# A change to a kernel

A Trainium2 kernel in Tile. Each change is traced through the code before it is run; then its result is given, and at the end why.

## The inputs

From the reference program:

~~~python
D_MODEL = 1024
BATCH = 1
SEQ = 1024
DEPTH = 1
CHUNK = 64
BAND_CHUNKS = 9
ATTN_HEADS = 8
HEAD_DIM = 64
ATTN_WIDTH = ATTN_HEADS * HEAD_DIM
POOL_WINDOWS = (2, 4, 8, 16)
POOL_GROUPS = len(POOL_WINDOWS)
POOL_WIDTH = D_MODEL // 2
POOL_GROUP_DIM = POOL_WIDTH // POOL_GROUPS
MAX_REL_DIST = 256
N_REL = 2 * MAX_REL_DIST + 1
D_FF = 2816
CONV_WIDTH = 3
N_BRANCH = 2
IN_WIDTH = 3 * ATTN_WIDTH + POOL_WIDTH + N_BRANCH * D_MODEL
EPS = 1e-6
kernel_name = "hybrid_chunk_attn_pool_sandwich"
_drawn_inputs = setup_inputs
def setup_inputs(seed: int = 0) -> dict:
    key = jax.random.key(seed)
    ks = jax.random.split(key, 20)
    f32 = jnp.float32
    def nrm(k, shape, s):
        return jax.random.normal(k, shape, f32) * s
    return {
        "x": jax.random.normal(ks[0], (BATCH, SEQ, D_MODEL), f32),
        "norm_mix_pre": 1.0 + nrm(ks[1], (DEPTH, D_MODEL), 0.05),
        "w_in": nrm(ks[2], (DEPTH, D_MODEL, IN_WIDTH), D_MODEL ** -0.5),
        "b_gate": nrm(ks[3], (DEPTH, N_BRANCH * D_MODEL), 0.01),
        "rel_bias": nrm(ks[4], (DEPTH, ATTN_HEADS, N_REL), 0.1),
        "w_attn_out": nrm(ks[5], (DEPTH, ATTN_WIDTH, D_MODEL), ATTN_WIDTH ** -0.5),
        "w_pool_group": nrm(ks[6], (DEPTH, POOL_GROUPS, POOL_GROUP_DIM, POOL_GROUP_DIM), POOL_GROUP_DIM ** -0.5),
        "pool_scale": 1.0 + nrm(ks[7], (DEPTH, POOL_WIDTH), 0.1),
        "w_pool_out": nrm(ks[8], (DEPTH, POOL_WIDTH, D_MODEL), POOL_WIDTH ** -0.5),
        "w_o": nrm(ks[9], (DEPTH, D_MODEL, D_MODEL), D_MODEL ** -0.5),
        "norm_mix_post": 1.0 + nrm(ks[10], (DEPTH, D_MODEL), 0.05),
        "norm_ffn_pre": 1.0 + nrm(ks[11], (DEPTH, D_MODEL), 0.05),
        "w_up": nrm(ks[12], (DEPTH, D_MODEL, 2 * D_FF), D_MODEL ** -0.5),
        "conv_w": nrm(ks[13], (DEPTH, CONV_WIDTH, 2 * D_FF), CONV_WIDTH ** -0.5),
        "conv_b": nrm(ks[14], (DEPTH, 2 * D_FF), 0.01),
        "w_down": nrm(ks[15], (DEPTH, D_FF, D_MODEL), D_FF ** -0.5),
        "norm_ffn_post": 1.0 + nrm(ks[16], (DEPTH, D_MODEL), 0.05),
    }
def setup_inputs(seed=0):
    import zlib
    import numpy as np
    out = dict(_drawn_inputs(seed))
    spreads = {}
    factors = {'b_gate': 8.0, 'rel_bias': 6.42, 'conv_b': 7.049}
    for name, (base, spread) in spreads.items():
        noise = np.random.default_rng([zlib.crc32(name.encode()), seed]).standard_normal(out[name].shape)
        drawn = base * np.exp(spread * noise) if base else spread * noise
        out[name] = __import__('jax').numpy.asarray(drawn.astype(out[name].dtype))
    for name, factor in factors.items():
        out[name] = (out[name] * factor).astype(out[name].dtype)
    return out
~~~

## The kernel

This version passes the check below. Parts that the changes do not touch are left out, as marked.

~~~python
from contextlib import ExitStack
import numpy as np
import concourse.bass as bass
import concourse.tile as tile
from concourse import mybir
from concourse._compat import with_exitstack
from concourse.masks import make_identity
F32 = mybir.dt.float32
F32R = mybir.dt.float32r
AF = mybir.ActivationFunctionType
ALU = mybir.AluOpType
PSUM = bass.MemoryType.PSUM
DRAM = bass.MemoryType.DRAM
P = 128
S = 1024
D = 1024
H = 8
DH = 64
DFF = 2816
NG = DFF // P
POOL_WINDOWS = (2, 4, 8, 16)
EPS = 1e-6
C_GPRE = 0
C_BGATE = 8
C_PSCALE = 24
C_CB = 28
C_CW = 72
C_INV = 204
NCOL = 220
IN_PAIRS = (
# ... lines 31 to 36 left out
def trunk(ctx, tc, xq, xn, w_in, cols, bias, w_ao, w_pg, w_po, w_o, gpost, w_up, w_dn, out):
    nc = tc.nc
    A, V, G = nc.scalar, nc.vector, nc.gpsimd
    def pool(st, name, bufs, **kw):
        if kw.get("space") is not DRAM:
            kw["reuse_waits"] = "tile"
        return st.enter_context(tc.tile_pool(name=name, bufs=bufs, **kw))
    const = pool(ctx, "const", 1)
    rawp = pool(ctx, "rawp", 6)
    wsp = pool(ctx, "wsp", 4)
    dram = ctx.enter_context(tc.tile_pool(name="dram", bufs=1, space=DRAM))
    q_d = dram.tile([4, 2, P, S], F32, name="q_d")
    k_d = dram.tile([4, 2, P, S], F32, name="k_d")
    v_d = dram.tile([4, 2, P, 1024], F32, name="v_d")
    u_d = dram.tile([4, P, S], F32, name="u_d")
    sig_d = dram.tile([16, P, S], F32, name="sig_d")
    mx_d = dram.tile([4, 2, P, S], F32, name="mx_d")
    tb_d = dram.tile([8, P, S], F32, name="tb_d")
    x1_d = dram.tile([8, P, D], F32, name="x1_d")
    g_d = dram.tile([NG, 2, P, S], F32, name="g_d")
    cv = const.tile([P, NCOL], F32, name="cv")
    ident = const.tile([P, P], F32, name="ident")
    def raw_tile(name):
        return rawp.tile([P, 2048], F32, tag="raw", name=name)
    def split(hi, lo, src, eng=None):
        A.copy(hi, src)
        (eng or V).tensor_tensor(lo, src, hi.bitcast(F32), ALU.subtract)
    def mm3(ps, wh, wl, xh, xl, start, stop):
        n = len(wh)
        for i in range(n):
            for p, (a, b) in enumerate(((wh, xh), (wh, xl), (wl, xh))):
                nc.tensor.matmul(
                    ps, a[i], b[i],
                    start=start and i == 0 and p == 0,
                    stop=stop and i == n - 1 and p == 2,
                    skip_group_check=True,
                )
    def split_w(src, name, eng=None):
        wh = wsp.tile([P, 4, P], F32R, tag="wh", name=f"wh_{name}")
        wl = wsp.tile([P, 4, P], F32R, tag="wl", name=f"wl_{name}")
        split(wh, wl, src, eng)
        return wh, wl
    def half_product(raw, X, psp, name, t, evict):
        w = raw.rearrange("p (f q k c) -> p f q k c", f=2, q=2, k=4)
        acc = [psp.tile([P, 512], F32, tag="XY"[t], name=f"{name}_{f}{t}") for f in range(2)]
        for i in range(2):
            for f in range(2):
                wh, wl = split_w(w[:, f, i], f"{name}_{t}{i}{f}")
                th, tl = X[i, t]
                mm3(acc[f], [wh[:, k] for k in range(4)], [wl[:, k] for k in range(4)],
                    [th[:, k] for k in range(4)], [tl[:, k] for k in range(4)], i == 0, i == 1)
        for f in range(2):
            evict(f, t, acc[f], None)
    def operands(tp, q):
        T, X = {}, {}
        def sp(name, src, tag=None):
            tag = tag or name
            hi = tp.tile([P, 4, 512], F32R, tag=f"{tag}h", name=f"{name}h")
            lo = tp.tile([P, 4, 512], F32R, tag=f"{tag}l", name=f"{name}l")
            for c in range(2):
                split(hi[:, 2 * c:2 * c + 2], lo[:, 2 * c:2 * c + 2], src[:, 2 * c:2 * c + 2])
            T[name] = (hi, lo)
            return hi, lo
        def sub(o, a, b, eng):
            for c in range(2):
                s = slice(2 * c, 2 * c + 2)
                eng.tensor_tensor(o[:, s], a[:, s], b[:, s], ALU.subtract)
        b11, b12, b21, b22 = q[0, 0], q[0, 1], q[1, 0], q[1, 1]
        def quadrant(i, j):
            X[i, j] = sp(f"B{i + 1}{j + 1}", q[i, j], "T4" if (i, j) == (0, 1) else None)
        def rest():
            sub(b11, b12, b11, V)
            sp("T1", b11)
            sub(b12, b22, b12, V)
            sub(b11, b22, b11, V)
            sp("T2", b11)
            sp("T3", b12)
            sub(b21, b21, b11, V)
            sp("T4", b21)
            return T
        return X, quadrant, rest
    def strassen(raw, T, psp, tmp, name, evict):
        w = raw.rearrange("p (f q k c) -> p f q k c", f=2, q=2, k=4)
        w11, w12, w21, w22 = w[:, 0, 0], w[:, 0, 1], w[:, 1, 0], w[:, 1, 1]
        def st(n):
            return tmp.tile([P, 4, P], F32, tag="S", name=f"{n}_{name}", bufs=4)
        def pt(n):
            return tmp.tile([P, 512], F32, tag="pp", name=f"{n}_{name}", bufs=6)
        s1, s2, s3, s4 = st("s1"), st("s2"), st("s3"), st("s4")
        G.tensor_tensor(s1, w21, w22, ALU.add)
        G.tensor_tensor(s2, s1, w11, ALU.subtract)
        G.tensor_tensor(s4, w12, s2, ALU.subtract)
        G.tensor_tensor(s3, w11, w21, ALU.subtract)
        X = psp.tile([P, 512], F32, tag="X", name=f"X_{name}")
        Y = psp.tile([P, 512], F32, tag="Y", name=f"Y_{name}")
        Z = psp.tile([P, 512], F32, tag="Z", name=f"Z_{name}")
        def prod(ps, wsrc, tn, start, n):
            wh, wl = split_w(wsrc, f"{n}_{name}")
            th, tl = T[tn]
            mm3(ps, [wh[:, i] for i in range(4)], [wl[:, i] for i in range(4)],
                [th[:, i] for i in range(4)], [tl[:, i] for i in range(4)], start, True)
        p1, p5, u2 = pt("p1"), pt("p5"), pt("u2")
        prod(X, w11, "B11", True, "1")
        A.copy(p1, X)
        prod(Y, s1, "T1", True, "5")
        A.copy(p5, Y)
        prod(X, s2, "T2", False, "6")
        A.copy(u2, X)
        prod(Y, s4, "B22", False, "3")
        evict(0, 1, Y, u2)
        prod(X, s3, "T3", False, "7")
        evict(1, 1, X, p5)
        prod(Z, w12, "B21", True, "2")
        evict(0, 0, Z, p1)
        prod(X, w22, "T4", False, "4")
        evict(1, 0, X, None)
    def rstd_of(r, ssq, tmp, n):
        v = tmp.tile([P, n], F32, tag="rs_v", name="rs_v")
        s = tmp.tile([P, n], F32, tag="rs_s", name="rs_s")
        a = tmp.tile([P, n], F32, tag="rs_a", name="rs_a")
        V.tensor_scalar(v, ssq, 1.0 / D, EPS, ALU.mult, ALU.add)
        A.activation(s, v, AF.Sqrt)
        V.reciprocal(r, s)
        if n == 1:
            V.scalar_tensor_tensor(a, r, r, v, ALU.mult, ALU.mult)
        else:
            V.tensor_tensor(a, r, r, ALU.mult)
            V.tensor_tensor(a, a, v, ALU.mult)
        V.tensor_scalar(a, a, -0.5, 1.5, ALU.mult, ALU.add)
        V.tensor_tensor(r, r, a, ALU.mult)
    with ExitStack() as ph:
        Tp = pool(ph, "Tp1", 1)
        tmp = pool(ph, "tmp1", 2)
        psp = pool(ph, "ps1", 2, space=PSUM)
        raws = {}
        def load_win(pi):
            raws[pi] = raw_tile(f"win{pi}")
            nc.sync.dma_start(raws[pi], w_in[pi])
        q = {}
        nc.sync.dma_start(cv, cols)
        for ij in ((0, 0), (0, 1), (1, 0), (1, 1)):
            t = raw_tile("xq")
            q[ij] = t.rearrange("p (k n) -> p k n", k=4)
            nc.sync.dma_start(t, xq[ij[0], ij[1]])
            if ij == (0, 0):
                load_win(0)
        load_win(1)
        make_identity(nc, ident)
        ones = const.tile([P, 1], F32, name="ones")
        G.memset(ones, 1.0)
        zeros = const.tile([P, 8], F32, name="zeros")
        G.memset(zeros, 0.0)
        def half_tile(name):
            return tmp.tile([P, 512], F32, tag="pp", bufs=6, name=name)
        def out_tile(f, dt=F32):
            return tmp.tile([P, 512], dt, tag="hl", bufs=4, name=f)
        ssq = psp.tile([P, 512], F32, tag="m", name="ssq")
        nc.tensor.matmul(ssq[:, 0:8], ident, zeros, start=True, stop=False, skip_group_check=True)
        X, quadrant, rest = operands(Tp, q)
        for i, j in ((0, 0), (0, 1), (1, 0), (1, 1)):
            t = q[i, j]
            for k in range(4):
                sq = half_tile("sq")
                A.activation(sq, t[:, k], AF.Square)
                for b in range(4):
                    nc.tensor.matmul(ssq[:, 4 * j + b:4 * j + b + 1], sq[:, b * P:(b + 1) * P], ones,
                                     start=False, stop=i == 1 and j == 1 and k == 3 and b == 3,
                                     skip_group_check=True)
                c = C_GPRE + 4 * i + k
                V.tensor_scalar(t[:, k], t[:, k], cv[:, c:c + 1], None, ALU.mult)
            quadrant(i, j)
        r8 = tmp.tile([P, 8], F32, tag="r8", name="r8")
        rstd_of(r8, ssq[:, 0:8], tmp, 8)
        rstd_b = tmp.tile([P, S], F32, tag="rstd_b", name="rstd_b", bufs=1)
        for j in range(2):
            rb = half_tile("rb").rearrange("p (b c) -> p b c", b=4)
            V.tensor_copy(rb, r8[:, 4 * j:4 * j + 4].unsqueeze(2).to_broadcast([P, 4, P]))
            rps = psp.tile([P, 512], F32, tag="m", name="rps")
            for b in range(4):
                nc.tensor.matmul(rps[:, b * P:(b + 1) * P], rb[:, b], ident, start=True, stop=True)
            A.copy(rstd_b[:, 512 * j:512 * j + 512], rps)
        def store_split(hd, ld, src):
            hi, lo = out_tile("hi", F32R), out_tile("lo", F32R)
            split(hi, lo, src)
            nc.sync.dma_start(hd, hi.bitcast(F32))
            nc.sync.dma_start(ld, lo.bitcast(F32))
        def evict_in(fb):
            def evict(f, t, ps, add):
                b = fb[f]
                s = slice(512 * t, 512 * t + 512)
                d = half_tile(f"d{b}_{t}")
                src = ps
                if add is not None:
                    V.tensor_tensor(d, ps, add, ALU.add)
                    src = d
                if b < 4:
                    V.scalar_tensor_tensor(d, src, DH ** -0.5, rstd_b[:, s], ALU.mult, ALU.mult)
                    store_split(q_d[b, 0][:, s], q_d[b, 1][:, s], d)
                    return
                V.tensor_tensor(d, src, rstd_b[:, s], ALU.mult)
                if b < 8:
                    store_split(k_d[b - 4, 0][:, s], k_d[b - 4, 1][:, s], d)
                elif b < 12:
                    pv = psp.tile([P, 512], F32, tag="m", name="vps")
                    for i in range(4):
                        nc.tensor.transpose(pv[:, i * P:(i + 1) * P], d[:, i * P:(i + 1) * P], ident)
                    pv = pv.rearrange("p (k h d) -> p k h d", k=4, h=2)
                    vt = tmp.tile([P, 4, 2, 2, DH], F32R, tag="o", bufs=3, name="vt")
                    split(vt[:, :, :, 0, :], vt[:, :, :, 1, :], pv)
                    nc.sync.dma_start(v_d[b - 8, t], vt.bitcast(F32).rearrange("p k h a d -> p (k h a d)"))
                elif b < 16:
                    nc.sync.dma_start(u_d[b - 12][:, s], d)
                else:
                    c = C_BGATE + b - 16
                    A.activation(d, d, AF.Sigmoid, bias=cv[:, c:c + 1])
                    nc.sync.dma_start(sig_d[b - 16][:, s], d)
            return evict
        def pooled_load(m):
            u = tmp.tile([P, S], F32, tag="o", name=f"u{m}", bufs=3)
            nc.sync.dma_start(u, u_d[m])
            return u
        def pooled_path(m, u):
            w = POOL_WINDOWS[m]
            src = u
            step = 1
            while step < w:
                dst = tmp.tile([P, S], F32, tag="o", bufs=3, name=f"pl{m}_{step}")
                V.tensor_copy(dst[:, :step], src[:, :step])
                V.tensor_tensor(dst[:, step:], src[:, step:], src[:, :S - step], ALU.add)
                src = dst
                step *= 2
            e = w - 1
            V.tensor_tensor(src[:, :e], src[:, :e], cv[:, C_INV:C_INV + e], ALU.mult)
            V.tensor_tensor(src[:, :e], src[:, :e], u[:, :e], ALU.subtract)
            V.scalar_tensor_tensor(src[:, e:], src[:, e:], 1.0 / w, u[:, e:], ALU.mult, ALU.subtract)
            wg = tmp.tile([P, P], F32, tag="S", bufs=4, name=f"wg{m}")
            nc.sync.dma_start(wg, w_pg[m])
            wgh = wsp.tile([P, P], F32R, tag="wh", name=f"wgh{m}")
            wgl = wsp.tile([P, P], F32R, tag="wl", name=f"wgl{m}")
            split(wgh, wgl, wg)
            for j in range(2):
                s = slice(512 * j, 512 * j + 512)
                ph_ = wsp.tile([P, 512], F32R, tag="wh", name=f"pdh{m}")
                pl_ = wsp.tile([P, 512], F32R, tag="wl", name=f"pdl{m}")
                split(ph_, pl_, src[:, s])
                ps = psp.tile([P, 512], F32, tag="m", name=f"mxp{m}")
                mm3(ps, [wgh], [wgl], [ph_], [pl_], True, True)
                mo = half_tile(f"mo{m}")
                A.activation(mo, ps, AF.Identity, scale=cv[:, C_PSCALE + m:C_PSCALE + m + 1])
                store_split(mx_d[m, 0][:, s], mx_d[m, 1][:, s], mo)
        for pi, fb in enumerate(IN_PAIRS):
            for n in (pi + 1, pi + 2):
                if n < len(IN_PAIRS) and n not in raws and pi >= 1:
                    load_win(n)
            u = pooled_load(pi - 7) if 7 <= pi < 11 else None
            if pi == 0:
                ev = evict_in(fb)
                for t in range(2):
                    half_product(raws[0], X, psp, "i0", t, ev)
                T = rest()
            else:
                strassen(raws[pi], T, psp, tmp, f"i{pi}", evict_in(fb))
            if u is not None:
                pooled_path(pi - 7, u)
    atp = ExitStack()
    ap_ = pool(atp, "atp", 1, side="right")
    ath = ap_.tile([P, 4, S], F32R, name="ath")
    atl = ap_.tile([P, 4, S], F32R, name="atl")
    sgp = pool(atp, "sgp", 2, side="right")
    def load_block(wsrc, m, name):
        wr = sgp.tile([P, 4, P], F32, tag="wr", name=f"wr_{name}{m}")
        nc.sync.dma_start(wr, wsrc[m])
        return wr
    def out_block(wr, m, xh, xl, ps_tile, name, eng=None):
        wh, wl = split_w(wr, f"{name}{m}", eng)
        r = []
        for j in range(2):
            ps = ps_tile()
            s = slice(512 * j, 512 * j + 512)
            mm3(ps, [wh[:, i] for i in range(4)], [wl[:, i] for i in range(4)],
                [xh[:, i, s] for i in range(4)], [xl[:, i, s] for i in range(4)], True, True)
            r.append((s, ps))
        return r
    with ExitStack() as ph:
# ... lines 321 to 324 left out
        mxh = atn.tile([P, 4, S], F32R, name="mxh", bufs=1)
        mxl = atn.tile([P, 4, S], F32R, name="mxl", bufs=1)
        PT = []
        for i in range(2):
            pth = atn.tile([P, 6, 256], F32R, name=f"pth{i}", bufs=1)
            ptl = atn.tile([P, 6, 256], F32R, name=f"ptl{i}", bufs=1)
# ... lines 331 to 334 left out
        def yb_tile():
            return psf.tile([P, 512], F32, tag="yb", name="ybp")
        vvs, heads, ybs = {}, {}, {}
        def load_pair(m):
            vv = rawp.tile([P, 8, 2, 2, DH], F32R, tag="raw", name=f"vv{m}")
            nc.sync.dma_start(vv.bitcast(F32).rearrange("p (t k) h a d -> p t (k h a d)", t=2),
                              v_d[m].rearrange("t p n -> p t n"))
            vvs[m] = vv
        def load_head(h):
            m, e = h // 2, h % 2
            r = slice(e * 64, e * 64 + 64)
            qs = atn.tile([P, S], F32R, tag="qs", name=f"qs{h}")
            kh = atn.tile([P, S], F32R, tag="kh", name=f"kh{h}")
            kl = atn.tile([P, S], F32R, tag="kl", name=f"kl{h}")
# ... lines 349 to 353 left out
            bt = atn.tile([P, 640], F32, tag="bt", name=f"bt{h}")
# ... lines 355 to 358 left out
        def load_yb(m):
            sg = sgp.tile([P, S], F32, tag="sg", name=f"sgb{m}")
            nc.sync.dma_start(sg, sig_d[8 + m])
            ybs[m] = sg, load_block(w_po, m, "yb")
        def head(h):
# ... lines 364 to 366 left out
            for J in range(4):
                pth, ptl = PT[J % 2]
                pes = []
                for a in range(2):
# ... lines 371 to 373 left out
                    pst = psS.tile([P, 1024], F32, tag="s", name="pst")
# ... lines 375 to 390 left out
                    sm = atn.tile([P, 640], F32, tag="sm", name="sm", bufs=3)
                    so = sm.rearrange("p (c n) -> p c n", c=2) if n == 640 else sm[:, :n]
                    st = atn.tile([P, 4], F32, tag="st", name="st", bufs=4)
                    V.tensor_tensor_reduce(so, sv, bv, -1.0, 3e38, ALU.add, ALU.min, st[:, 0:1])
                    pe = atn.tile([P, 640], F32, tag="pe", name="pe", bufs=4)
# ... lines 396 to 409 left out
                for runs in banks:
                    tp = psT.tile([P, 512], F32, tag="t", name="tp")
# ... lines 412 to 425 left out
                if J % 2 == 0:
                    f = psf.tile([P, 512], F32, tag="f", name="f")
# ... lines 428 to 439 left out
                sm2 = atn.tile([P, 512], F32, tag="sm2", name="sm2")
# ... lines 441 to 444 left out
        def yb_block(m):
            sg, wr = ybs[m]
            for s, ps in out_block(wr, m, mxh, mxl, yb_tile, "yb", G):
                V.tensor_tensor(sg[:, s], ps, sg[:, s], ALU.mult)
            nc.sync.dma_start(tb_d[m], sg)
# ... lines 450 to 465 left out
    mix = [[mp.tile([P, 8, 512], F32R, name=f"mix{j}{x}") for x in "hl"] for j in range(2)]
    wopa = pool(mixp, "wopa", 4)
    wo = []
    def load_wo(k2):
        raw = raw_tile(f"wo{k2}")
        nc.sync.dma_start(raw.rearrange("p (k n) -> p k n", k=2),
                          w_o[2 * k2:2 * k2 + 2].rearrange("k p n -> p k n"))
        return raw
    def split_wo(raw, wop):
        for k in range(2):
            hi = wop.tile([P, D], F32R, tag="woh", name="woh")
            lo = wop.tile([P, D], F32R, tag="wol", name="wol")
            split(hi, lo, raw[:, k * D:(k + 1) * D])
            wo.append((hi, lo))
    with ExitStack() as ph:
# ... lines 481 to 483 left out
        def load_ya(m):
            sg = yp.tile([P, S], F32, tag="sga", name=f"sga{m}")
            nc.sync.dma_start(sg, sig_d[m])
            tb = yp.tile([P, S], F32, tag="tb", name=f"tb{m}")
            nc.sync.dma_start(tb, tb_d[m])
            yas[m] = sg, tb, load_block(w_ao, m, "ya")
        load_ya(0)
        wraw = [load_wo(k2) for k2 in range(4)]
        for m in range(8):
# ... lines 493 to 495 left out
            for j, (s, ps) in enumerate(out_block(wr, m, ath, atl,
                                                  lambda: psy.tile([P, 512], F32, tag="y", name="y"), "ya")):
                V.tensor_tensor(sg[:, s], ps, sg[:, s], ALU.mult)
                V.tensor_tensor(tb[:, s], sg[:, s], tb[:, s], ALU.add)
                split(mix[j][0][:, m], mix[j][1][:, m], tb[:, s])
            if m in (2, 5):
                split_wo(wraw[m // 3], wopa)
    atp.close()
    wopb = pool(mixp, "wopb", 4)
    for k2 in range(2, 4):
        split_wo(wraw[k2], wopb)
    raws = {}
    def load_wup(g):
        raws[g] = raw_tile(f"wup{g}")
        nc.sync.dma_start(raws[g], w_up[g])
    q = {(i, j): raw_tile(f"h2_{i}{j}").rearrange("p (k n) -> p k n", k=4)
         for i, j in ((0, 0), (1, 0), (0, 1), (1, 1))}
    with ExitStack() as ph:
        tmp = pool(ph, "tmp4", 2, side="right")
        psw = pool(ph, "psw", 3, space=PSUM)
        pst4 = pool(ph, "pst4", 1, space=PSUM)
        gp = tmp.tile([P, D], F32, name="gp", bufs=1)
        gf = tmp.tile([P, D], F32, name="gf", bufs=1)
        nc.sync.dma_start(gp, gpost[0:1].to_broadcast([P, D]))
        nc.sync.dma_start(gf, gpost[1:2].to_broadcast([P, D]))
        xts = {}
        def load_x(t):
            xts[t] = tmp.tile([P, D], F32, tag="xt", name=f"xt{t}")
            nc.sync.dma_start(xts[t], xn[t])
        load_x(0)
        load_wup(0)
        load_wup(1)
        for t in range(8):
            if t < 7:
                load_x(t + 1)
            xt = xts[t]
            ps = psw.tile([P, D], F32, tag="wo", name=f"wops{t}")
            mh, ml = mix[t // 4]
            sl = slice((t % 4) * P, (t % 4) * P + P)
            for k in range(8):
                for x, (a, b) in enumerate(((mh, 0), (mh, 1), (ml, 0))):
                    for c in range(2):
                        nc.tensor.matmul(ps[:, 512 * c:512 * c + 512], a[:, k, sl],
                                         wo[k][b][:, 512 * c:512 * c + 512],
                                         start=k == 0 and x == 0, stop=k == 7 and x == 2)
            st = tmp.tile([P, 4], F32, tag="st4", name=f"st{t}")
            x1 = tmp.tile([P, D], F32, tag="x1", name=f"x1_{t}")
            tg = tmp.tile([P, D], F32, tag="tg", name=f"tg{t}", bufs=1)
            A.activation(x1, ps, AF.Square, accum_out=st[:, 0:1])
            V.tensor_tensor(tg, ps, gp, ALU.mult)
            rstd_of(st[:, 1:2], st[:, 0:1], tmp, 1)
            V.scalar_tensor_tensor(x1, tg, st[:, 1:2], xt, ALU.mult, ALU.add)
            nc.sync.dma_start(x1_d[t], x1)
            A.activation(xt, x1, AF.Square, accum_out=st[:, 2:3])
            V.tensor_tensor(tg, x1, gf, ALU.mult)
            rstd_of(st[:, 3:4], st[:, 2:3], tmp, 1)
            V.tensor_scalar(xt, tg, st[:, 3:4], None, ALU.mult)
            tp = pst4.tile([P, D], F32, tag="tp4", name=f"tp{t}")
            for b in range(8):
                nc.tensor.transpose(tp[:, b * P:(b + 1) * P], xt[:, b * P:(b + 1) * P], ident)
            js = slice((t % 4) * P, (t % 4) * P + P)
            for i in range(2):
                A.copy(q[i, t // 4][:, :, js],
                       tp[:, 512 * i:512 * i + 512].rearrange("p (k n) -> p k n", k=4))
    mixp.close()
    with ExitStack() as ph:
        Tp = pool(ph, "Tp5", 1)
        tmp = pool(ph, "tmp5", 2)
        psp = pool(ph, "ps5", 2, space=PSUM)
        X, quadrant, rest = operands(Tp, q)
        for i, j in ((0, 0), (1, 0), (0, 1), (1, 1)):
            quadrant(i, j)
        for g in range(NG):
            for n in (g + 1, g + 2):
                if n < NG and n not in raws:
                    load_wup(n)
            hu = [tmp.tile([P, S], F32, tag="hu", name=f"hu{g}_{f}", bufs=3) for f in range(2)]
            def evict(f, t, ps, add, hu=hu):
                d = hu[f][:, 512 * t:512 + 512 * t]
                if add is None:
                    A.copy(d, ps)
                else:
                    V.tensor_tensor(d, ps, add, ALU.add)
            if g == 0:
                for t in range(2):
                    half_product(raws[0], X, psp, "u0", t, evict)
                T = rest()
# ... lines 583 to 585 left out
            for f in range(2):
                b = g + NG * f
                c = tmp.tile([P, S], F32, tag="hc", name=f"hc{g}_{f}", bufs=3)
                A.activation(c, hu[f], AF.Identity, scale=cv[:, C_CW + 88 + b:C_CW + 89 + b],
                             bias=cv[:, C_CB + b:C_CB + b + 1])
                for i in range(2):
                    n = 2 - i
                    w = C_CW + 44 * i + b
                    V.scalar_tensor_tensor(c[:, n:], hu[f][:, :S - n], cv[:, w:w + 1], c[:, n:],
                                           ALU.mult, ALU.add)
                hc.append(c)
            A.activation(hc[1], hc[1], AF.Gelu_apprx_tanh)
            V.tensor_tensor(hc[0], hc[0], hc[1], ALU.mult)
            split(hc[1].bitcast(F32R), hc[0].bitcast(F32R), hc[0])
            nc.sync.dma_start(g_d[g, 0], hc[1])
            nc.sync.dma_start(g_d[g, 1], hc[0])
    with ExitStack() as ph:
        gpl = pool(ph, "gpl", 12)
        wdp = pool(ph, "wdp", 4)
        tmp = pool(ph, "tmp6", 2)
        psd = pool(ph, "psd", 4, space=PSUM)
        gp = tmp.tile([P, D], F32, name="gp6", bufs=1)
        nc.sync.dma_start(gp, gpost[2:3].to_broadcast([P, D]))
        NC2 = NG // 2
        gg, wr = {}, {}
        def load_dn(n):
            hh, k2 = divmod(n, NC2)
            wr[n] = raw_tile(f"wd{n}")
            nc.sync.dma_start(wr[n].rearrange("p (k n) -> p k n", k=2),
                              w_dn[2 * k2:2 * k2 + 2].rearrange("k p n -> p k n"))
            t = []
            for x in range(2):
                g2 = gpl.tile([P, 2, 512], F32R, tag=f"g{x}", name=f"g{x}_{n}")
                nc.sync.dma_start(g2.bitcast(F32),
                                  g_d[2 * k2:2 * k2 + 2, x, :, 512 * hh:512 * hh + 512]
                                  .rearrange("k p n -> p k n"))
                t.append(g2)
            gg[n] = t
        def load_x1(tt):
            x1 = tmp.tile([P, D], F32, tag="x16", name=f"x16_{tt}")
            nc.sync.dma_start(x1, x1_d[tt])
            return x1
        load_dn(0)
        for hh in range(2):
            pss = [psd.tile([P, D], F32, tag="dn", name=f"dn{hh}_{t}") for t in range(4)]
            for k2 in range(NC2):
                n = hh * NC2 + k2
                for a in (n + 1, n + 2):
                    if a < 2 * NC2 and a not in gg:
                        load_dn(a)
                wd = []
                for k in range(2):
                    hi = wdp.tile([P, D], F32R, tag="wdh", name=f"wdh{n}")
                    lo = wdp.tile([P, D], F32R, tag="wdl", name=f"wdl{n}")
                    split(hi, lo, wr[n][:, k * D:(k + 1) * D])
                    wd.append((hi, lo))
                for t in range(4):
                    sl = slice(t * P, t * P + P)
                    for k in range(2):
                        for x, (a, b) in enumerate(((0, 0), (0, 1), (1, 0))):
                            for c in range(2):
                                nc.tensor.matmul(
                                    pss[t][:, 512 * c:512 * c + 512], gg[n][a][:, k, sl],
                                    wd[k][b][:, 512 * c:512 * c + 512],
                                    start=k2 == 0 and k == 0 and x == 0,
                                    stop=k2 == NC2 - 1 and k == 1 and x == 2)
            for t in range(4):
                tt = 4 * hh + t
                ps = pss[t]
                x1 = load_x1(tt)
                st = tmp.tile([P, 4], F32, tag="st6", name=f"st6_{tt}")
                o = tmp.tile([P, D], F32, tag="o6", name=f"o6_{tt}")
                sq = tmp.tile([P, D], F32, tag="sq6", name=f"sq6_{tt}", bufs=1)
                A.activation(sq, ps, AF.Square, accum_out=st[:, 0:1])
                V.tensor_tensor(o, ps, gp, ALU.mult)
                rstd_of(st[:, 1:2], st[:, 0:1], tmp, 1)
                V.scalar_tensor_tensor(o, o, st[:, 1:2], x1, ALU.mult, ALU.add)
                nc.sync.dma_start(out[tt], o)
def _layout(inp):
    a = {k: np.asarray(v) for k, v in inp.items()}
    x = a["x"][0]
    r = {}
    r["xq"] = x.T.reshape(2, 4, P, 2, 512).transpose(0, 3, 2, 1, 4).reshape(2, 2, P, 2048)
    r["xn"] = x.reshape(8, P, D)
    def pairs(w, pr):
        nb = w.shape[1] // P
        w = w.reshape(2, 4, P, nb, P)
        w = w[:, :, :, np.array(pr)]
        return w.transpose(3, 2, 4, 0, 1, 5).reshape(len(pr), P, 2048)
    r["w_in"] = pairs(a["w_in"][0], IN_PAIRS)
    inv = np.broadcast_to((1.0 / np.arange(1, 17)).astype(np.float32)[:, None], (16, P))
    cw = a["conv_w"][0].reshape(3 * 44, P)
    r["cols"] = np.concatenate([
        a["norm_mix_pre"][0].reshape(8, P), a["b_gate"][0].reshape(16, P),
        a["pool_scale"][0].reshape(4, P), a["conv_b"][0].reshape(44, P), cw, inv], 0).T
    idx = np.clip(np.arange(P)[:, None] + 512 - np.arange(640)[None, :], -256, 256) + 256
    r["bias"] = a["rel_bias"][0][:, idx]
    def blocks(w):
        return w.reshape(4, P, 8, P).transpose(2, 1, 0, 3)
    r["w_ao"] = blocks(a["w_attn_out"][0])
    r["w_pg"] = a["w_pool_group"][0]
    r["w_po"] = blocks(a["w_pool_out"][0])
    r["w_o"] = a["w_o"][0].reshape(8, P, D)
    r["gpost"] = np.concatenate([a["norm_mix_post"], a["norm_ffn_pre"], a["norm_ffn_post"]], 0)
    r["w_up"] = pairs(a["w_up"][0], [(i, NG + i) for i in range(NG)])
    r["w_dn"] = a["w_down"][0].reshape(NG, P, D)
    return {k: np.ascontiguousarray(v) for k, v in r.items()}
def kernel(**inputs):
    import concourse.bacc as bacc
    from concourse.bass_utils import run_bass_kernel_spmd
    nc = bacc.Bacc("TRN2", target_bir_lowering=False, num_devices=1, dynamic_dma_scratch_size=1024)
    arrays, args = {}, []
    for name, a in _layout(inputs).items():
        arrays[f"in_{name}"] = a
        args.append(nc.dram_tensor(f"in_{name}", a.shape, mybir.dt.from_np(a.dtype),
                                   kind="ExternalInput").ap())
    args.append(nc.dram_tensor("out_0_dram", (8, P, D), F32, kind="ExternalOutput").ap())
    with tile.TileContext(nc) as tc:
        trunk(tc, *args)
    r = run_bass_kernel_spmd(nc, [arrays], core_ids=[0])
    return r.results[0]["out_0_dram"].reshape(1, S, D)
~~~

## The check

Each version is built for the chip and then run in the instruction-level simulator with its race detector on. The run must end, and the outputs must be finite and agree with the reference within bounds. A version can fail by a data race, a semaphore race, a deadlock, NaN or inf, wrong values, a read of memory that it has not written, or a refusal by the build. The simulator fills memory that was never written with NaN and refuses most reads of bytes that still belong to an earlier tile. Tile gives a tile its slot at its first write; tiles of one tag take their slots in the order in which the code first writes them, while other ready work may be reordered; a deadlock over slots is found when the kernel is built.

## Change 1, to the kernel above

~~~diff
--- before.py
+++ after.py
@@ -20,13 +20,12 @@
 NG = DFF // P
 POOL_WINDOWS = (2, 4, 8, 16)
 EPS = 1e-6
-C_GPRE = 0
-C_BGATE = 8
-C_PSCALE = 24
-C_CB = 28
-C_CW = 72
-C_INV = 204
-NCOL = 220
+C_BGATE = 0
+C_PSCALE = 16
+C_CB = 20
+C_CW = 64
+C_INV = 196
+NCOL = 212
 IN_PAIRS = (
     [(0, 4), (1, 5), (2, 6), (3, 7)]
     + [(12, 13), (14, 15)]
@@ -34,7 +33,7 @@
     + [(16 + m, 24 + m) for m in range(8)]
 )
 @with_exitstack
-def trunk(ctx, tc, xq, xn, w_in, cols, bias, w_ao, w_pg, w_po, w_o, gpost, w_up, w_dn, out):
+def trunk(ctx, tc, xn, w_in, cols, bias, w_ao, w_pg, w_po, w_o, gains, w_up, w_dn, out):
     nc = tc.nc
     A, V, G = nc.scalar, nc.vector, nc.gpsimd
     def pool(st, name, bufs, **kw):
@@ -164,6 +163,14 @@
             V.tensor_tensor(a, a, v, ALU.mult)
         V.tensor_scalar(a, a, -0.5, 1.5, ALU.mult, ALU.add)
         V.tensor_tensor(r, r, a, ALU.mult)
+    def transpose_to(q, src, t, ps_tile):
+        js = slice((t % 4) * P, (t % 4) * P + P)
+        for i in range(2):
+            ps = ps_tile()
+            for b in range(4):
+                c = (4 * i + b) * P
+                nc.tensor.transpose(ps[:, b * P:(b + 1) * P], src[:, c:c + P], ident)
+            A.copy(q[i, t // 4][:, :, js], ps.rearrange("p (k n) -> p k n", k=4))
     with ExitStack() as ph:
         Tp = pool(ph, "Tp1", 1)
         tmp = pool(ph, "tmp1", 2)
@@ -172,52 +179,40 @@
         def load_win(pi):
             raws[pi] = raw_tile(f"win{pi}")
             nc.sync.dma_start(raws[pi], w_in[pi])
-        q = {}
+        def load_x1(t):
+            xt = tmp.tile([P, D], F32, tag="o", name=f"x{t}", bufs=4)
+            nc.sync.dma_start(xt, xn[t])
+            return xt
+        xts = [load_x1(0)]
+        gb = tmp.tile([P, D], F32, tag="o", name="gb", bufs=4)
+        nc.sync.dma_start(gb, gains[0:1].to_broadcast([P, D]))
+        load_win(0)
         nc.sync.dma_start(cv, cols)
-        for ij in ((0, 0), (0, 1), (1, 0), (1, 1)):
-            t = raw_tile("xq")
-            q[ij] = t.rearrange("p (k n) -> p k n", k=4)
-            nc.sync.dma_start(t, xq[ij[0], ij[1]])
-            if ij == (0, 0):
-                load_win(0)
-        load_win(1)
         make_identity(nc, ident)
-        ones = const.tile([P, 1], F32, name="ones")
-        G.memset(ones, 1.0)
-        zeros = const.tile([P, 8], F32, name="zeros")
-        G.memset(zeros, 0.0)
         def half_tile(name):
             return tmp.tile([P, 512], F32, tag="pp", bufs=6, name=name)
         def out_tile(f, dt=F32):
             return tmp.tile([P, 512], dt, tag="hl", bufs=4, name=f)
-        ssq = psp.tile([P, 512], F32, tag="m", name="ssq")
-        nc.tensor.matmul(ssq[:, 0:8], ident, zeros, start=True, stop=False, skip_group_check=True)
+        q = {(i, j): raw_tile(f"xq{i}{j}").rearrange("p (k n) -> p k n", k=4)
+             for i, j in ((0, 0), (1, 0), (0, 1), (1, 1))}
         X, quadrant, rest = operands(Tp, q)
-        for i, j in ((0, 0), (0, 1), (1, 0), (1, 1)):
-            t = q[i, j]
-            for k in range(4):
-                sq = half_tile("sq")
-                A.activation(sq, t[:, k], AF.Square)
-                for b in range(4):
-                    nc.tensor.matmul(ssq[:, 4 * j + b:4 * j + b + 1], sq[:, b * P:(b + 1) * P], ones,
-                                     start=False, stop=i == 1 and j == 1 and k == 3 and b == 3,
-                                     skip_group_check=True)
-                c = C_GPRE + 4 * i + k
-                V.tensor_scalar(t[:, k], t[:, k], cv[:, c:c + 1], None, ALU.mult)
-            quadrant(i, j)
-        r8 = tmp.tile([P, 8], F32, tag="r8", name="r8")
-        rstd_of(r8, ssq[:, 0:8], tmp, 8)
-        rstd_b = tmp.tile([P, S], F32, tag="rstd_b", name="rstd_b", bufs=1)
-        for j in range(2):
-            rb = half_tile("rb").rearrange("p (b c) -> p b c", b=4)
-            V.tensor_copy(rb, r8[:, 4 * j:4 * j + 4].unsqueeze(2).to_broadcast([P, 4, P]))
-            rps = psp.tile([P, 512], F32, tag="m", name="rps")
-            for b in range(4):
-                nc.tensor.matmul(rps[:, b * P:(b + 1) * P], rb[:, b], ident, start=True, stop=True)
-            A.copy(rstd_b[:, 512 * j:512 * j + 512], rps)
-        def store_split(hd, ld, src):
+        def norm_in(t):
+            if t < 7:
+                xts.append(load_x1(t + 1))
+            xt = xts[t]
+            st = tmp.tile([P, 2], F32, tag="st1", name=f"st1_{t}")
+            sq = tmp.tile([P, D], F32, tag="o", name="sq", bufs=4)
+            A.activation(sq, xt, AF.Square, accum_out=st[:, 0:1])
+            rstd_of(st[:, 1:2], st[:, 0:1], tmp, 1)
+            V.scalar_tensor_tensor(xt, xt, st[:, 1:2], gb, ALU.mult, ALU.mult)
+            transpose_to(q, xt, t, lambda: psp.tile([P, 512], F32, tag="m", name="xps"))
+        def store_split(hd, ld, src, scale=None):
             hi, lo = out_tile("hi", F32R), out_tile("lo", F32R)
-            split(hi, lo, src)
+            if scale is None:
+                split(hi, lo, src)
+            else:
+                A.activation(hi, src, AF.Copy, scale=scale)
+                V.scalar_tensor_tensor(lo, src, scale, hi.bitcast(F32), ALU.mult, ALU.subtract)
             nc.sync.dma_start(hd, hi.bitcast(F32))
             nc.sync.dma_start(ld, lo.bitcast(F32))
         def evict_in(fb):
@@ -225,34 +220,31 @@
                 b = fb[f]
                 s = slice(512 * t, 512 * t + 512)
                 d = half_tile(f"d{b}_{t}")
-                src = ps
                 if add is not None:
                     V.tensor_tensor(d, ps, add, ALU.add)
-                    src = d
+                elif b < 16:
+                    A.copy(d, ps)
                 if b < 4:
-                    V.scalar_tensor_tensor(d, src, DH ** -0.5, rstd_b[:, s], ALU.mult, ALU.mult)
-                    store_split(q_d[b, 0][:, s], q_d[b, 1][:, s], d)
-                    return
-                V.tensor_tensor(d, src, rstd_b[:, s], ALU.mult)
-                if b < 8:
+                    store_split(q_d[b, 0][:, s], q_d[b, 1][:, s], d, DH ** -0.5)
+                elif b < 8:
                     store_split(k_d[b - 4, 0][:, s], k_d[b - 4, 1][:, s], d)
                 elif b < 12:
                     pv = psp.tile([P, 512], F32, tag="m", name="vps")
                     for i in range(4):
                         nc.tensor.transpose(pv[:, i * P:(i + 1) * P], d[:, i * P:(i + 1) * P], ident)
                     pv = pv.rearrange("p (k h d) -> p k h d", k=4, h=2)
-                    vt = tmp.tile([P, 4, 2, 2, DH], F32R, tag="o", bufs=3, name="vt")
+                    vt = tmp.tile([P, 4, 2, 2, DH], F32R, tag="o", bufs=4, name="vt")
                     split(vt[:, :, :, 0, :], vt[:, :, :, 1, :], pv)
                     nc.sync.dma_start(v_d[b - 8, t], vt.bitcast(F32).rearrange("p k h a d -> p (k h a d)"))
                 elif b < 16:
                     nc.sync.dma_start(u_d[b - 12][:, s], d)
                 else:
                     c = C_BGATE + b - 16
-                    A.activation(d, d, AF.Sigmoid, bias=cv[:, c:c + 1])
+                    A.activation(d, ps if add is None else d, AF.Sigmoid, bias=cv[:, c:c + 1])
                     nc.sync.dma_start(sig_d[b - 16][:, s], d)
             return evict
         def pooled_load(m):
-            u = tmp.tile([P, S], F32, tag="o", name=f"u{m}", bufs=3)
+            u = tmp.tile([P, S], F32, tag="o", name=f"u{m}", bufs=4)
             nc.sync.dma_start(u, u_d[m])
             return u
         def pooled_path(m, u):
@@ -260,7 +252,7 @@
             src = u
             step = 1
             while step < w:
-                dst = tmp.tile([P, S], F32, tag="o", bufs=3, name=f"pl{m}_{step}")
+                dst = tmp.tile([P, S], F32, tag="o", bufs=4, name=f"pl{m}_{step}")
                 V.tensor_copy(dst[:, :step], src[:, :step])
                 V.tensor_tensor(dst[:, step:], src[:, step:], src[:, :S - step], ALU.add)
                 src = dst
@@ -291,8 +283,13 @@
             u = pooled_load(pi - 7) if 7 <= pi < 11 else None
             if pi == 0:
                 ev = evict_in(fb)
-                for t in range(2):
-                    half_product(raws[0], X, psp, "i0", t, ev)
+                for j in range(2):
+                    for t in range(4 * j, 4 * j + 4):
+                        norm_in(t)
+                    for i in range(2):
+                        quadrant(i, j)
+                    half_product(raws[0], X, psp, "i0", j, ev)
+                    load_win(j + 1)
                 T = rest()
             else:
                 strassen(raws[pi], T, psp, tmp, f"i{pi}", evict_in(fb))
@@ -513,20 +510,36 @@
     with ExitStack() as ph:
         tmp = pool(ph, "tmp4", 2, side="right")
         psw = pool(ph, "psw", 3, space=PSUM)
-        pst4 = pool(ph, "pst4", 1, space=PSUM)
+        pst4 = pool(ph, "pst4", 2, space=PSUM)
         gp = tmp.tile([P, D], F32, name="gp", bufs=1)
         gf = tmp.tile([P, D], F32, name="gf", bufs=1)
-        nc.sync.dma_start(gp, gpost[0:1].to_broadcast([P, D]))
-        nc.sync.dma_start(gf, gpost[1:2].to_broadcast([P, D]))
+        nc.sync.dma_start(gp, gains[1:2].to_broadcast([P, D]))
+        nc.sync.dma_start(gf, gains[2:3].to_broadcast([P, D]))
         xts = {}
         def load_x(t):
-            xts[t] = tmp.tile([P, D], F32, tag="xt", name=f"xt{t}")
+            xts[t] = tmp.tile([P, D], F32, tag="xt", name=f"xt{t}", bufs=3)
             nc.sync.dma_start(xts[t], xn[t])
+        pss = []
+        def norms(t, xt, ps):
+            st = tmp.tile([P, 4], F32, tag="st4", name=f"st{t}")
+            x1 = tmp.tile([P, D], F32, tag="x1", name=f"x1_{t}", bufs=1)
+            tg = tmp.tile([P, D], F32, tag="tg", name=f"tg{t}", bufs=1)
+            A.activation(x1, ps, AF.Square, accum_out=st[:, 0:1])
+            V.tensor_tensor(tg, ps, gp, ALU.mult)
+            rstd_of(st[:, 1:2], st[:, 0:1], tmp, 1)
+            V.scalar_tensor_tensor(x1, tg, st[:, 1:2], xt, ALU.mult, ALU.add)
+            nc.sync.dma_start(x1_d[t], x1)
+            A.activation(xt, x1, AF.Square, accum_out=st[:, 2:3])
+            V.tensor_tensor(tg, x1, gf, ALU.mult)
+            rstd_of(st[:, 3:4], st[:, 2:3], tmp, 1)
+            V.tensor_scalar(xt, tg, st[:, 3:4], None, ALU.mult)
+            transpose_to(q, xt, t, lambda: pst4.tile([P, 512], F32, tag="tp4", name="tp4"))
         load_x(0)
+        load_x(1)
         load_wup(0)
         load_wup(1)
         for t in range(8):
-            if t < 7:
+            if 0 < t < 7:
                 load_x(t + 1)
             xt = xts[t]
             ps = psw.tile([P, D], F32, tag="wo", name=f"wops{t}")
@@ -538,25 +551,10 @@
                         nc.tensor.matmul(ps[:, 512 * c:512 * c + 512], a[:, k, sl],
                                          wo[k][b][:, 512 * c:512 * c + 512],
                                          start=k == 0 and x == 0, stop=k == 7 and x == 2)
-            st = tmp.tile([P, 4], F32, tag="st4", name=f"st{t}")
-            x1 = tmp.tile([P, D], F32, tag="x1", name=f"x1_{t}")
-            tg = tmp.tile([P, D], F32, tag="tg", name=f"tg{t}", bufs=1)
-            A.activation(x1, ps, AF.Square, accum_out=st[:, 0:1])
-            V.tensor_tensor(tg, ps, gp, ALU.mult)
-            rstd_of(st[:, 1:2], st[:, 0:1], tmp, 1)
-            V.scalar_tensor_tensor(x1, tg, st[:, 1:2], xt, ALU.mult, ALU.add)
-            nc.sync.dma_start(x1_d[t], x1)
-            A.activation(xt, x1, AF.Square, accum_out=st[:, 2:3])
-            V.tensor_tensor(tg, x1, gf, ALU.mult)
-            rstd_of(st[:, 3:4], st[:, 2:3], tmp, 1)
-            V.tensor_scalar(xt, tg, st[:, 3:4], None, ALU.mult)
-            tp = pst4.tile([P, D], F32, tag="tp4", name=f"tp{t}")
-            for b in range(8):
-                nc.tensor.transpose(tp[:, b * P:(b + 1) * P], xt[:, b * P:(b + 1) * P], ident)
-            js = slice((t % 4) * P, (t % 4) * P + P)
-            for i in range(2):
-                A.copy(q[i, t // 4][:, :, js],
-                       tp[:, 512 * i:512 * i + 512].rearrange("p (k n) -> p k n", k=4))
+            if t:
+                norms(t - 1, xts[t - 1], pss[t - 1])
+            pss.append(ps)
+        norms(7, xts[7], pss[7])
     mixp.close()
     with ExitStack() as ph:
         Tp = pool(ph, "Tp5", 1)
@@ -605,7 +603,7 @@
         tmp = pool(ph, "tmp6", 2)
         psd = pool(ph, "psd", 4, space=PSUM)
         gp = tmp.tile([P, D], F32, name="gp6", bufs=1)
-        nc.sync.dma_start(gp, gpost[2:3].to_broadcast([P, D]))
+        nc.sync.dma_start(gp, gains[3:4].to_broadcast([P, D]))
         NC2 = NG // 2
         gg, wr = {}, {}
         def load_dn(n):
@@ -613,14 +611,11 @@
             wr[n] = raw_tile(f"wd{n}")
             nc.sync.dma_start(wr[n].rearrange("p (k n) -> p k n", k=2),
                               w_dn[2 * k2:2 * k2 + 2].rearrange("k p n -> p k n"))
-            t = []
-            for x in range(2):
-                g2 = gpl.tile([P, 2, 512], F32R, tag=f"g{x}", name=f"g{x}_{n}")
-                nc.sync.dma_start(g2.bitcast(F32),
-                                  g_d[2 * k2:2 * k2 + 2, x, :, 512 * hh:512 * hh + 512]
-                                  .rearrange("k p n -> p k n"))
-                t.append(g2)
-            gg[n] = t
+            g2 = (gpl if n else rawp).tile([P, 4, 512], F32R, tag="g" if n else "raw", name=f"g2_{n}")
+            nc.sync.dma_start(g2.bitcast(F32),
+                              g_d[2 * k2:2 * k2 + 2, :, :, 512 * hh:512 * hh + 512]
+                              .rearrange("k x p n -> p (k x) n"))
+            gg[n] = g2
         def load_x1(tt):
             x1 = tmp.tile([P, D], F32, tag="x16", name=f"x16_{tt}")
             nc.sync.dma_start(x1, x1_d[tt])
@@ -635,8 +630,8 @@
                         load_dn(a)
                 wd = []
                 for k in range(2):
-                    hi = wdp.tile([P, D], F32R, tag="wdh", name=f"wdh{n}")
-                    lo = wdp.tile([P, D], F32R, tag="wdl", name=f"wdl{n}")
+                    wt = (wdp if n else rawp).tile([P, 2, D], F32R, tag="wd" if n else "raw", name=f"wd{n}")
+                    hi, lo = wt[:, 0], wt[:, 1]
                     split(hi, lo, wr[n][:, k * D:(k + 1) * D])
                     wd.append((hi, lo))
                 for t in range(4):
@@ -645,7 +640,7 @@
                         for x, (a, b) in enumerate(((0, 0), (0, 1), (1, 0))):
                             for c in range(2):
                                 nc.tensor.matmul(
-                                    pss[t][:, 512 * c:512 * c + 512], gg[n][a][:, k, sl],
+                                    pss[t][:, 512 * c:512 * c + 512], gg[n][:, 2 * k + a, sl],
                                     wd[k][b][:, 512 * c:512 * c + 512],
                                     start=k2 == 0 and k == 0 and x == 0,
                                     stop=k2 == NC2 - 1 and k == 1 and x == 2)
@@ -665,7 +660,6 @@
     a = {k: np.asarray(v) for k, v in inp.items()}
     x = a["x"][0]
     r = {}
-    r["xq"] = x.T.reshape(2, 4, P, 2, 512).transpose(0, 3, 2, 1, 4).reshape(2, 2, P, 2048)
     r["xn"] = x.reshape(8, P, D)
     def pairs(w, pr):
         nb = w.shape[1] // P
@@ -676,7 +670,7 @@
     inv = np.broadcast_to((1.0 / np.arange(1, 17)).astype(np.float32)[:, None], (16, P))
     cw = a["conv_w"][0].reshape(3 * 44, P)
     r["cols"] = np.concatenate([
-        a["norm_mix_pre"][0].reshape(8, P), a["b_gate"][0].reshape(16, P),
+        a["b_gate"][0].reshape(16, P),
         a["pool_scale"][0].reshape(4, P), a["conv_b"][0].reshape(44, P), cw, inv], 0).T
     idx = np.clip(np.arange(P)[:, None] + 512 - np.arange(640)[None, :], -256, 256) + 256
     r["bias"] = a["rel_bias"][0][:, idx]
@@ -686,7 +680,7 @@
     r["w_pg"] = a["w_pool_group"][0]
     r["w_po"] = blocks(a["w_pool_out"][0])
     r["w_o"] = a["w_o"][0].reshape(8, P, D)
-    r["gpost"] = np.concatenate([a["norm_mix_post"], a["norm_ffn_pre"], a["norm_ffn_post"]], 0)
+    r["gains"] = np.concatenate([a["norm_mix_pre"], a["norm_mix_post"], a["norm_ffn_pre"], a["norm_ffn_post"]], 0)
     r["w_up"] = pairs(a["w_up"][0], [(i, NG + i) for i in range(NG)])
     r["w_dn"] = a["w_down"][0].reshape(NG, P, D)
     return {k: np.ascontiguousarray(v) for k, v in r.items()}
~~~

### Trace

1. The hunks in order.
 - Constants: `C_GPRE` goes, the other column offsets drop by 8, `NCOL` is 212.
 - Signature: `xq` goes, `gpost` becomes `gains`.
 - `transpose_to`: new helper (one PSUM tile per channel half, 4 transposes, one ACT copy).
 - Phase 1: x is loaded by token rows and normalised first. Tag "o" goes from 3 to 4 bufs; `rstd_b`, `r8`, `ones`, `zeros` and the `ssq` matmuls go.
 - `store_split`: optional scale. `evict_in`: no rstd factor.
 - `pi == 0`: norm, quadrant and half product interleaved; `load_win(j + 1)` inside.
 - Phase 4: `norms(t - 1)` runs behind the matmuls of t; "xt" 3 bufs, "x1" 1, `pst4` 2 bufs.
 - Phase 6: g and wd tiles merged; those of n = 0 come from `rawp`.
 - `_layout`: `xq` gone, `gains` has four rows.

2. Columns. b_gate takes 0–15, pool_scale 16–19, conv_b 20–63, conv_w 64–195, inv 196–211, so 212 in all. The constants are 0, 16, 20, 64, 196. The argument order of `trunk` (xn, w_in, cols, bias, w_ao, w_pg, w_po, w_o, gains, w_up, w_dn, out) equals the dictionary order plus the output.
 Gains rows are mix_pre, mix_post, ffn_pre, ffn_post. The code reads row 0 in phase 1, rows 1 and 2 in phase 4, row 3 in phase 6. All agree.

3. Does `transpose_to` put x where `xq` did? The old layout has q[i,j][p,k,n] = x[token 512j+n, channel 512i+128k+p]. The helper reads `src[:, c:c + P]` with c = (4i+b)·128, giving channels on partitions and tokens on columns, and writes `q[i, t // 4][:, :, js]` with js = (t%4)·128. For t = 5, i = 1, b = 2, the channels are 768–895, columns 128–255 of half 1. Correct.
 The transpose takes fp32 input into an fp32 tile of exactly 2 KiB, one bank. `ident` is written by `make_identity` before `norm_in(0)`.

4. The norm. `accum_out=st[:, 0:1]` gives the token's sum of squares, `rstd_of(..., 1)` takes its `n == 1` branch, and the `scalar_tensor_tensor` multiplies by rstd (per partition = token) and `gb` (per column = channel). This equals the former gain on partitions and rstd on columns. Downstream factors are removed in step: `evict_in` has no `rstd_b` left, and q gets `DH ** -0.5` in `store_split`.

5. Do four "o" slots suffice? First writes: x0, gb, x1, sq0. At t = 1, x2 needs a slot: x0 ends with its transposes and sq0 with the Square, both earlier in code. Then sq1 takes the other. A middle trip t = 4 holds gb, x4, x5, sq4. At t = 7 no load occurs.
 The question is whether slots rotate strictly, which would send sq1 to gb's slot while gb is read until t = 7. The passing `pooled_path` with w = 16 writes u, then pl1, pl2, pl4, pl8 in three slots while u is read at the end. Strict rotation would give pl4 u's slot and block for ever, so a freed slot is taken from a pool. The suspicion closes on those lines.

6. Tag "raw", six slots. Phase 1 first writes: win0, q00, q10 (t = 0), win1, q01, q11 (t = 4): six. win2 is the seventh and is written after `half_product(raws[0], X, psp, "i0", j, ev)` with j = 1, the last reader of win0. win3 at pi = 1 uses a q slot, whose last reader is in `rest()`. In `rest()`, T4 shares its slot with B12, whose last reader is the half product of j = 1, already written. No cycle.

7. Are quadrants complete when split? For j = 0, t = 0–3 write all four 128-column parts of q00 and q10 before `quadrant(i, 0)`; j = 1 likewise. `half_product` with t = j reads `X[0, j]` and `X[1, j]`, both made. The PSUM tags X, Y, Z, m at two bufs give eight banks as before.

8. `store_split` with scale: ACT writes `hi` as F32R from `src` times 0.125, and V writes `lo` = 0.125·src − hi. The Trainium skill's ScalarE page says an ACTIVATE computes func(scale·in+bias). Even if Copy dropped the scale, hi + lo would still sum to the scaled value, up to fp32r rounding of lo.
 In `evict`, `d` is written by the add, by `A.copy(d, ps)` for b < 16, or by the Sigmoid straight from `ps` for b ≥ 16 with no add. Every branch writes d before reading it.

9. SBUF in phase 1: "o" adds 4096 bytes per partition, `rstd_b` returns 4096, and cv, ones, zeros and r8 shrink against the small st1. No growth.

10. Phase 4. PSUM: three 2-bank tiles plus two 1-bank tiles, eight banks. `ps` of t−1 and t are live together, against three slots. "xt": at t = 1, x0, x1, x2 are live; at t = 2, x3 needs x0, released by `norms(0)` in trip 1; at t = 6, x7 needs x4, released by `norms(4)` in trip 5. The last call `norms(7, xts[7], pss[7])` finishes q[·,1].
 "x1" with one slot makes the next Square wait for the previous DMA store and readers; all of those precede it. xt +4096 and x1 −4096 bytes cancel. Raw: wup0, wup1 and four h2 tiles, with the wraw tiles already split.

11. Names. `load_x1`, `xts`, `pss`, `q` and `tmp` are rebound later in `trunk`. `norm_in` is called only in phase 1 and `norms` only in phase 4, each before the rebinding, so the late-bound names resolve correctly.

12. Phase 6 data. `"k x p n -> p (k x) n"`: the k stride is twice the x stride, so the group is one step. Index `2 * k + a` picks chunk k, part a, where part 0 is hi (`hc[1]`) and 1 lo (`hc[0]`). Sizes: 12 × 8 KiB replaces 2 × 12 × 4 KiB; wd 4 × 8 KiB replaces 2 × 4 × 4 KiB.

13. Phase 6 raw slots. First writes: wr0, g2_0, wr1, wr2, then the two wd tiles of n = 0: six. wr3 comes at n = 1, when wr0 has had its last split; wr4 follows wr1's splits. The phase 5 wup tiles precede all of these and depend on none of them. Each raw tile is 8 KiB, and `vv` already uses F32R under that tag. For n = 11 the wdp branch is taken. g2_0 reads g_d rows 0–1, written at g = 0 and 1.

14. Weighing. No step leaves a fault. The riskiest new access is `gb` held in tag "o" through 15 further first writes, closed by step 5 (u held in the same way in `pooled_path`). Next is the six-tile raw group at n = 0, which closes because wr0's last reader precedes wr3's write. The forecast is a pass.

Verdict before the run: it passes the check (chance of passing: 88 in 100).

### Result

The version passed the check.

## Why change 1 passed

A near version deadlocked:

~~~text
DeadlockException: Deadlock detected!
Tile sq_106 (needed by I-107, InstActivation from kernel.py::206) is waiting for a slot of tag 'o' of pool 'tmp1' (bufs=4); all of that tag's slots are held by gb_88, x0_86, x1_90, x2_103.
Tile wh_i0_100_425 (needed by I-427, InstTensorCopy from kernel.py::61) is waiting for a slot of tag 'wh' of pool 'wsp' (bufs=4); all of that tag's slots are held by wh_i0_000_225, wh_i0_001_241, wh_i0_010_257, wh_i0_011_273.
If the tiles on a line above must be live at the same time, raise bufs= for their tag or give some of them another tag.
  line 697, in kernel: with tile.TileContext(nc) as tc:
~~~

From that version to this one:

~~~diff
--- before.py
+++ after.py
@@ -187,5 +187,4 @@
         gb = tmp.tile([P, D], F32, tag="o", name="gb", bufs=4)
         nc.sync.dma_start(gb, gains[0:1].to_broadcast([P, D]))
-        xts.append(load_x1(1))
         load_win(0)
         nc.sync.dma_start(cv, cols)
@@ -199,6 +198,6 @@
         X, quadrant, rest = operands(Tp, q)
         def norm_in(t):
-            if t < 6:
-                xts.append(load_x1(t + 2))
+            if t < 7:
+                xts.append(load_x1(t + 1))
             xt = xts[t]
             st = tmp.tile([P, 2], F32, tag="st1", name=f"st1_{t}")
@@ -519,10 +518,10 @@
         xts = {}
         def load_x(t):
-            xts[t] = tmp.tile([P, D], F32, tag="xt", name=f"xt{t}")
+            xts[t] = tmp.tile([P, D], F32, tag="xt", name=f"xt{t}", bufs=3)
             nc.sync.dma_start(xts[t], xn[t])
         pss = []
         def norms(t, xt, ps):
             st = tmp.tile([P, 4], F32, tag="st4", name=f"st{t}")
-            x1 = tmp.tile([P, D], F32, tag="x1", name=f"x1_{t}")
+            x1 = tmp.tile([P, D], F32, tag="x1", name=f"x1_{t}", bufs=1)
             tg = tmp.tile([P, D], F32, tag="tg", name=f"tg{t}", bufs=1)
             A.activation(x1, ps, AF.Square, accum_out=st[:, 0:1])
@@ -537,8 +536,9 @@
             transpose_to(q, xt, t, lambda: pst4.tile([P, 512], F32, tag="tp4", name="tp4"))
         load_x(0)
+        load_x(1)
         load_wup(0)
         load_wup(1)
         for t in range(8):
-            if t < 7:
+            if 0 < t < 7:
                 load_x(t + 1)
             xt = xts[t]
~~~

The tightest place is tag `"o"` of `tmp1`, with `bufs=4`. `gb` holds one slot until the last trip. `sq` must be first written while its own `xt` is live, because the Square reads `xt` and the later multiply and transposes release it. That leaves one slot for prefetched rows. `xts.append(load_x1(t + 1))` keeps to it: at t = 0 the tag holds x0, gb, x1, then sq.

The near version ran `xts.append(load_x1(1))` early and loaded `t + 2` inside `norm_in`. Its first writes were x0, gb, x1, x2, exactly the holders named: `gb_88, x0_86, x1_90, x2_103`. `sq_106` was the fifth, and no slot could free, since x0's release comes after the Square that writes `sq`.

The `wh_i0_100_425` line is likely a consequence. The four `wh_i0_0..` tiles wait for half-product matmuls that need quadrants the blocked norm never fills.

The deciding rule, that a tile waits at its first write until a slot of its tag is released, is in the stated check and the message. The build found the cycle, so no program existed. The simulator pass does not test the chip.

The trace in hindsight. The forecast was right. Step 5 decided it: it lists x0, gb, x1, sq0 as the four first writes and shows x0 and sq0 ending before x2 and sq1 need slots. Its middle trip (gb, x4, x5, sq4) recounts to four, and step 14's 15 later first writes are seven x tiles and eight sq tiles. The pass settles the doubts over slot rotation and the six raw tiles of steps 6 and 13 for this build. Step 13's wup claim passes over lines left out of phase 5. The near version's two `xt` and two `x1` buffers are not named in its message, so whether they alone would block is not run.

To carry over. When a prefetch is deepened in a tag that also holds a long-lived tile and a scratch tile, count first writes up to the scratch tile: if the scratch is needed before any holder can be released, the slots must cover all of them.
